# A change to a kernel

A Trainium2 kernel in raw Bass. Each change is traced through the code before it is run; then its result is given, and at the end why.

## The inputs

From the reference program:

~~~python
D_MODEL = 1024
BATCH = 1
SEQ = 128
DEPTH = 1
DEC_BATCH = 1
DEC_SEQ = 1024
PAST_LEN = 128
GRID_W = 64
D_FOURIER = 512
N_FOURIER_GROUPS = 8
FOURIER_GROUP = D_FOURIER // N_FOURIER_GROUPS
D_RWKV = D_MODEL - D_FOURIER
HEAD_SIZE = 64
N_RWKV_HEADS = D_RWKV // HEAD_SIZE
DECAY_LORA = 64
ICLR_LORA = 64
GATE_LORA = 128
D_RWKV_IN = 3 * D_RWKV + 2 * DECAY_LORA + 2 * ICLR_LORA + GATE_LORA
D_IN = D_FOURIER + D_RWKV_IN
D_FF = 2816
N_MOD = 9
RMS_EPS = 1e-6
GN_EPS = 64e-5
kernel_name = 'hybrid_fnet_rwkv7_diffusion_step'
_drawn_inputs = setup_inputs
def setup_inputs(seed: int = 0) -> dict:
    key = jax.random.key(seed)
    ks = jax.random.split(key, 32)
    f32 = jnp.float32
    def nrm(k, shape, s):
        return jax.random.normal(k, shape, f32) * s
    def unif(k, shape, lo, hi):
        return jax.random.uniform(k, shape, f32, lo, hi)
    L = DEPTH
    st_shape = (DEC_BATCH, DEPTH, N_RWKV_HEADS, HEAD_SIZE, HEAD_SIZE)
    return {
        'x_prompt': nrm(ks[0], (BATCH, SEQ, D_MODEL), 1.0),
        'x_sample': nrm(ks[1], (DEC_BATCH, DEC_SEQ, D_MODEL), 1.0),
        'state_fwd': nrm(ks[2], st_shape, 0.5),
        'state_bwd': nrm(ks[3], st_shape, 0.5),
        'c': nrm(ks[4], (DEC_BATCH, D_MODEL), 1.0),
        'c_ctx': nrm(ks[5], (D_MODEL,), 1.0),
        'w_mod': nrm(ks[6], (L, D_MODEL, N_MOD * D_MODEL), 0.5 * D_MODEL ** -0.5),
        'b_mod': nrm(ks[7], (L, N_MOD * D_MODEL), 0.02),
        'norm_g': 1.0 + nrm(ks[8], (L, 3, D_MODEL), 0.05),
        'ffn_w_gate': nrm(ks[9], (L, 2, D_MODEL, D_FF), D_MODEL ** -0.5),
        'ffn_w_up': nrm(ks[10], (L, 2, D_MODEL, D_FF), D_MODEL ** -0.5),
        'ffn_w_down': nrm(ks[11], (L, 2, D_FF, D_MODEL), D_FF ** -0.5),
        'w_in': nrm(ks[12], (L, D_MODEL, D_IN), D_MODEL ** -0.5),
        'shift_mu': unif(ks[13], (L, D_RWKV_IN), 0.2, 0.8),
        'decay_w0': unif(ks[14], (L, 2, D_RWKV), -6.0, -1.0),
        'decay_w2': nrm(ks[15], (L, 2, DECAY_LORA, D_RWKV), 0.5 * DECAY_LORA ** -0.5),
        'iclr_a0': nrm(ks[16], (L, 2, D_RWKV), 0.1),
        'iclr_a2': nrm(ks[17], (L, 2, ICLR_LORA, D_RWKV), 0.5 * ICLR_LORA ** -0.5),
        'gate_g2': nrm(ks[18], (L, GATE_LORA, D_RWKV), GATE_LORA ** -0.5),
        'k_k': 0.85 + nrm(ks[19], (L, D_RWKV), 0.05),
        'k_a': 1.0 + nrm(ks[20], (L, D_RWKV), 0.05),
        'r_k': nrm(ks[21], (L, D_RWKV), 0.1),
        'ln_x_w': 1.0 + nrm(ks[22], (L, D_RWKV), 0.05),
        'ln_x_b': nrm(ks[23], (L, D_RWKV), 0.02),
        'w_out': nrm(ks[24], (L, D_MODEL, D_MODEL), D_MODEL ** -0.5),
        'final_norm': 1.0 + nrm(ks[25], (D_MODEL,), 0.05),
    }
def setup_inputs(seed=0):
    import zlib
    import numpy as np
    out = dict(_drawn_inputs(seed))
    spreads = {}
    factors = {'state_fwd': 8.0, 'state_bwd': 8.0, 'ln_x_w': 8.0, 'ln_x_b': 34.479}
    for name, (base, spread) in spreads.items():
        noise = np.random.default_rng([zlib.crc32(name.encode()), seed]).standard_normal(out[name].shape)
        drawn = base * np.exp(spread * noise) if base else spread * noise
        out[name] = jnp.asarray(drawn.astype(out[name].dtype))
    for name, factor in factors.items():
        out[name] = (out[name] * factor).astype(out[name].dtype)
    return out
~~~

## The kernel

This version passes the check below. Parts that the changes do not touch are left out, as marked.

~~~python
from contextlib import ExitStack
from itertools import count
import numpy as np
import concourse.bass as bass
from concourse import mybir
ALU = mybir.AluOpType
ACT = mybir.ActivationFunctionType
F32 = mybir.dt.float32
F32R = mybir.dt.float32r
BF16 = mybir.dt.bfloat16
P = 128
D = 1024
KD = D // P
TS = 1024
TP = 128
T = TS + TP
NT = T // P
NC = 3
CW = T // NC
# ... lines 20 to 22 left out
GROUPS = FF // P // 2
# ... lines 24 to 31 left out
RMS_EPS = 1e-6
# ... lines 33 to 38 left out
C_ID, C_MASK, C_ONE, C_BLK, C_CLS = 0, 128, 384, 512, 640
# ... lines 40 to 61 left out
class Steps:
    def __init__(self, sem, names):
        self.sem, self.names, self.n = sem, list(names), 0
        self.count = {name: i + 1 for i, name in enumerate(self.names)}
        assert len(self.count) == len(self.names)
    def did(self, name, ins):
        assert self.names[self.n] == name, (self.names[self.n], name)
        self.n += 1
        ins.then_inc(self.sem, 1)
    def wait(self, eng, name):
        eng.wait_ge(self.sem, self.count[name])
class Stage:
    def __init__(self, nc):
        self.nc, self.sems, self.ctx = nc, [], ExitStack()
    def sem(self, name):
        s = self.ctx.enter_context(self.nc.semaphore(name))
        self.sems.append(s)
        return s
# ... lines 80 to 99 left out
        lo, hi = max(a, c * CW), min(b, (c + 1) * CW)
# ... lines 101 to 109 left out
        pe_t = Steps(pe_s, ["prm", "bias"] + [f"x{n}" for n in range(2 * NT)])
        dve_t = Steps(dve_s, ["prm", "bias"] + [f"x{n}" for n in range(0, 2 * NT, 2)])
        act_t = Steps(act_s, [f"x{n}" for n in range(1, 2 * NT, 2)])
        rows = [(io["c"], "c"), (io["c_ctx"].rearrange("(a n) -> a n", a=1), "c_ctx"),
                (io["norm_g"].rearrange("l i n -> (l i) n"), "norm_g"),
                (io["final_norm"].rearrange("(a n) -> a n", a=1), "final_norm"), (io["shift_mu"], "shift_mu"),
                (io["decay_w0"].rearrange("l i n -> (l i) n"), "w0"), (io["iclr_a0"].rearrange("l i n -> (l i) n"), "a0"),
                (io["k_k"], "k_k"), (io["k_a"], "k_a"), (io["r_k"], "r_k"), (io["ln_x_w"], "ln_w"), (io["ln_x_b"], "ln_b")]
# ... lines 118 to 167 left out
def mod_stage(nc, io, sb):
    SLOTS = 3
    with Stage(nc) as st, nc.psum_tensor("md_ps", [P, 4, 512], F32) as ps, \
# ... lines 171 to 173 left out
        c_zero, c_ready, summed, copied = st.sem("c_zero"), st.sem("c_ready"), st.sem("summed"), st.sem("copied")
        turned, quad_copied, own, done = st.sem("turned"), st.sem("quad_copied"), st.sem("own"), st.sem("done")
        wsrc = io["w_mod"].rearrange("l (k p) n -> p (l k) n", p=P)
        with st.block() as block:
# ... lines 178 to 190 left out
            def _(act):
                act.wait_ge(c_zero, 1)
                for s, name in enumerate(("c", "c_ctx")):
                    at, n = PRM[name]
# ... lines 195 to 215 left out
            def _(dve):
# ... lines 217 to 241 left out
                at, n = PRM["norm_g"]
                steps.did("sc", dve.tensor_scalar(mv[:, :, 1, :], mv[:, :, 1, :], 1.0, None, ALU.add))
                steps.wait(dve, "sc")
                for i in range(3):
                    m = mod[:, (3 * i + 1) * KD:(3 * i + 2) * KD, :]
                    last = dve.tensor_tensor(m, m, sb["prm"][:, at + i * KD:at + (i + 1) * KD].unsqueeze(2)
                                             .to_broadcast([P, KD, 2]), ALU.mult)
                steps.did("g", last)
# ... lines 250 to 269 stand in the diff
            return self.sb["prm"][:, at:at + 1]
        return self.sb["mod"][:, (3 * self.i + 1) * KD + k, s:s + 1]
    def shift(self, k, s):
# ... lines 273 to 339 stand in the diff
                                                                     rstd, ALU.mult, ALU.mult))
                continue
# ... lines 342 to 355 stand in the diff
    x = sb["x"]
    with Stage(nc) as st, nc.psum_tensor(f"ff_ps{f}", [P, 8, 512], F32) as ps, \
            nc.sbuf_tensor(f"ff_raw{f}", [P, RAW, D], F32) as raw, nc.sbuf_tensor(f"ff_whi{f}", [P, UNITS, D], F32R) as w_hi, \
            nc.sbuf_tensor(f"ff_wlo{f}", [P, UNITS, D], F32R) as w_lo, \
            nc.sbuf_tensor(f"ff_s{f}", [P, 4, CW], F32) as buf, nc.sbuf_tensor(f"ff_n{f}", [P, 2, T], F32) as tmp, \
            nc.sbuf_tensor(f"ff_uhi{f}", [P, 2, T], F32R) as hid_hi, nc.sbuf_tensor(f"ff_ulo{f}", [P, 2, T], F32R) as hid_lo, \
# ... lines 362 to 368 stand in the diff
        gate_free, up_free, down_free = st.sem("gate_free"), st.sem("up_free"), st.sem("down_free")
        hid_hi_s, hid_lo_s = st.sem("hid_hi_s"), st.sem("hid_lo_s")
        TILES, DOWNS = 2 * NC, NC * KD
        def unit_src(g, u):
            if u in (D0, D1):
                return io["ffn_w_down"][0, f, bass.ds((g * 2 + (u - D0)) * P, P), :]
# ... lines 375 to 379 left out
        with st.block() as block:
            @block.sync
            def _(sp):
                for u in range(RAW):
                    sp.dma_start(unit_dst(raw, u, u), unit_src(0, u)).then_inc(raw_in[u], 16)
                def rest(g):
                    for u in range(RAW, UNITS):
                        sp.wait_ge(w_lo_s, g * UNITS + (u - RAW + 1))
                        sp.dma_start(unit_dst(raw, u, u % RAW), unit_src(g, u)).then_inc(raw_in[u % RAW], 16)
                with sp.Fori(0, GROUPS - 1) as g:
                    rest(g)
                    for u in range(RAW):
                        sp.wait_ge(w_lo_s, g * UNITS + (u + RAW + 1))
                        sp.dma_start(unit_dst(raw, u, u), unit_src(g + 1, u)).then_inc(raw_in[u], 16)
# ... lines 394 to 404 stand in the diff
                            if c == 0:
                                pe.wait_ge(w_lo_s, g * UNITS + (u + 1))
                            pe.wait_ge(free, g * TILES + (t + 1))
                            for k in range(KD):
                                ks = slice(k * P, (k + 1) * P)
                                last = mm3(pe, ps[:, base + t % 2, 0:CW], w_hi[:, u, ks], w_lo[:, u, ks],
                                           h_hi[:, k, cols], h_lo[:, k, cols], k == 0, k == KD - 1)
                            last.then_inc(done, 1)
                    for n in range(DOWNS):
                        c, o = n // KD, n % KD
                        if n == 0:
                            pe.wait_ge(w_lo_s, g * UNITS + UNITS)
                        if o == 0:
                            pe.wait_ge(hid_lo_s, g * TILES + (NC + c + 1))
                        pe.wait_ge(down_free, g * DOWNS + (n + 1))
                        for m in range(2):
                            os = slice(o * P, (o + 1) * P)
                            cols = slice(c * CW, (c + 1) * CW)
# ... lines 423 to 432 stand in the diff
                def split(g, u):
                    act.wait_ge(raw_in[u % RAW], (g * 2 + (u // RAW + 1)) * 16)
                    act.activation(w_hi[:, u, :], raw[:, u % RAW, :], ACT.Copy).then_inc(w_hi_s, 1)
                def hidden(g, t):
                    act.wait_ge(gate_done, g * TILES + (t + 1))
                    act.wait_ge(up_free, g * TILES + (t + 1))
                    act.activation(silu[:, t % 2, :], ps[:, t % 2, 0:CW], ACT.Silu).then_inc(gate_free, 1)
                    m, c = t // NC, t % NC
                    act.wait_ge(up_free, g * TILES + (t + 3))
# ... lines 442 to 466 stand in the diff
            @block.vector
            def _(dve):
                dve.sem_inc(up_free, 2)
                def split(g, u):
                    dve.wait_ge(w_hi_s, g * UNITS + (u + 1))
                    dve.tensor_tensor(w_lo[:, u, :], raw[:, u % RAW, :], w_hi[:, u, :].bitcast(F32), ALU.subtract)\
                       .then_inc(w_lo_s, 1)
                def hidden(g, t):
                    m, c = t // NC, t % NC
                    dve.wait_ge(gate_free, g * TILES + (t + 3))
                    dve.wait_ge(up_done, g * TILES + (t + 1))
                    dve.tensor_tensor(hid[:, t % 2, :], ps[:, 2 + t % 2, 0:CW], silu[:, t % 2, :], ALU.mult)\
                       .then_inc(up_free, 1)
                    dve.wait_ge(hid_hi_s, g * TILES + (t + 1))
                    dve.tensor_tensor(hid_lo[:, m, c * CW:(c + 1) * CW], hid[:, t % 2, :],
                                      hid_hi[:, m, c * CW:(c + 1) * CW].bitcast(F32), ALU.subtract).then_inc(hid_lo_s, 1)
                def update(g, n):
                    c, o = n // KD, n % KD
                    dve.wait_ge(down_done, g * DOWNS + (n + 1))
                    for s, a, b in parts(c):
                        xs = x[:, o, c * CW + a:c * CW + b]
                        last = dve.scalar_tensor_tensor(xs, ps[:, 4 + n % 4, a:b],
                                                        sb["mod"][:, (3 * (2 * f) + 2) * KD + o, s:s + 1], xs,
# ... lines 490 to 516 stand in the diff
def project_stage(nc, io, sb, h_hi, h_lo, zd, u):
    RAW = 2
    with Stage(nc) as st, nc.psum_tensor("pj_ps", [P, 8, 512], F32) as ps, \
            nc.sbuf_tensor("pj_raw", [P, RAW, D], F32) as raw, nc.sbuf_tensor("pj_whi", [P, 2, D], F32R) as w_hi, \
# ... lines 521 to 527 stand in the diff
        z_copied, shifted, own, mu_s, z_free = st.sem("z_copied"), st.sem("shifted"), st.sem("own"), st.sem("mu_s"), st.sem("z_free")
        wsrc = io["w_in"][0].rearrange("(k p) n -> p k n", p=P)
        NU = NP
        PAIRS, LAST = NZ // 2, NZ - 1
        ADDS = 6
        TILES = NZ + NU
# ... lines 534 to 537 left out
        with st.block() as block:
            @block.sync
            def _(sp):
# ... lines 541 to 554 left out
                for n in range(2 * AHEAD, NZ):
                    store(n, n % 2)
                    if n + 4 < TILES:
                        sp.wait_ge(w_lo_s, n + 3)
                        load(sp, n + 4, n % 2)
                sp.wait_ge(z_out[0], 16 * (PAIRS + 1))
# ... lines 561 to 580 stand in the diff
                    tile(n, n % 2)
            @block.scalar
            def _(act):
                act.sem_inc(chunk_free, 2 * NC)
                def z_tile(i, b):
                    act.wait_ge(z_free, i + 1)
                    for c in range(NC):
                        act.wait_ge(chunk_done, i * NC + (c + 1))
                        act.activation(z[:, b, c * CW:(c + 1) * CW], ps[:, 4 * b + c, 0:CW], ACT.Copy).then_inc(chunk_free, 1)
# ... lines 590 to 601 stand in the diff
                        upper(i * 2 + b + 2, b, (i + 2) * 16)
                for n in range(2 * PAIRS, TILES):
# ... lines 604 to 613 left out
            def _(dve):
                dve.sem_inc(z_free, 2)
                at, _n = PRM["shift_mu"]
# ... lines 617 to 625 left out
                def lower(i, b):
                    dve.wait_ge(w_hi_s, i + 1)
                    dve.tensor_tensor(w_lo[:, b, :], raw[:, b, :], w_hi[:, b, :].bitcast(F32), ALU.subtract).then_inc(w_lo_s, 1)
                def z_tile(i, b, stored):
# ... lines 630 to 641 left out
                    for n, (dst, src, j) in enumerate(adds):
                        dve.wait_ge(own, i * ADDS + (n + 1))
                        ins = dve.scalar_tensor_tensor(dst, src, m[:, j:j + 1], dst, ALU.mult, ALU.add)
                        if n < ADDS - 1:
                            ins.then_inc(own, 1)
                        else:
# ... lines 648 to 659 stand in the diff
                with dve.Fori(1, PAIRS) as i:
                    for b in range(2):
                        z_tile(i * 2 + b, b, i * 16)
                        lower(i * 2 + (b + 2), b)
                z_tile(LAST, LAST % 2, 16 * PAIRS)
                for n in range(2 * PAIRS + 2, TILES):
                    lower(n, n % 2)
def fourier_stage(nc, io, sb, u, md):
    H = TS // 2
    HT = H // P
    with Stage(nc) as st, nc.psum_tensor("fo_ps", [P, 8, 512], F32) as ps, \
            nc.sbuf_tensor("fo_f", [P, 2, 256], F32) as feat, nc.sbuf_tensor("fo_eo", [P, 2, NP, H], F32) as eo, \
            nc.sbuf_tensor("fo_t", [P, HT, 2, NP, P], F32) as f, nc.sbuf_tensor("fo_fp", [P, NP, 256], F32) as fp, \
# ... lines 673 to 679 left out
        pe_t = Steps(st.sem("pe_s"), ["p0", "p1", "h"] + TOK + ["prompt", "mid"] + [f"{n}{j}" for j in range(NP) for n in "SC"])
        dve_t = Steps(st.sem("dve_s"), ["zero", "first", "e", "o"] + [n for n in TOK if n[0] == "e"] + ["mid"] +
                      [f"{n}{j}" for j in range(NP) for n in ("plus", "minus")])
        act_t = Steps(st.sem("act_s"), ["p0", "p1", "h"] + [n for n in TOK if n[0] == "o"] + ["prompt"] +
                      [f"S{j}" for j in range(NP)])
        with st.block() as block:
# ... lines 686 to 698 left out
            def _(pe):
# ... lines 700 to 708 left out
                for n, name in enumerate(TOK):
                    a, t = n // HT, n % HT
                    bank = (3 + n) % 8
# ... lines 712 to 748 left out
                dve_t.did("first", dve.tensor_copy(eo[:, 0, :, 0:1], u[:, :, 0:1]))
# ... lines 750 to 796 left out
        act_t = Steps(st.sem("act_s"), [f"m{k}" for k in range(KD)] + [f"w{o}" for o in range(KD)])
        dve_t = Steps(st.sem("dve_s"), [f"m{k}" for k in range(KD)] + ["w0", "w1"] +
                      [n for o in range(KD) for n in [f"x{o}_{c}" for c in range(NC)] + [f"w{o + 2}"] * (o + 2 < KD)])
        pe_t = Steps(st.sem("pe_s"), [f"o{o}_{c}" for o in range(KD) for c in range(NC)])
# ... lines 801 to 845 left out
                def lower(o):
                    act_t.wait(dve, f"w{o}")
                    dve_t.did(f"w{o}", dve.tensor_tensor(w_lo[:, o % 2, :], raw[:, o % 2, :],
                                                         w_hi[:, o % 2, :].bitcast(F32), ALU.subtract))
# ... lines 850 to 862 left out
    def __init__(self, nc, ctx):
        def sbuf(name, shape, dt=F32):
            return ctx.enter_context(nc.sbuf_tensor("rw_" + name, shape, dt))
        self.lora = sbuf("lora", [P, 3, T])
        self.reset = sbuf("reset", [P, T], BF16)
        self.w2, self.a2, self.g2 = sbuf("w2", [P, P]), sbuf("a2", [P, P]), sbuf("g2", [P, P])
        self.pp = sbuf("pp", [P, 10])
        self.pn = sbuf("pn", [P, 10])
        self.kk = sbuf("kk", [P, T])
        self.sq = sbuf("sq", [P, T])
        self.bonus = sbuf("bonus", [P, T])
        self.inv = sbuf("inv", [P, 2 * NT])
        self.rkv = sbuf("rkv", [P, 3, T])
        self.ar = sbuf("ar", [P, 2, 2, T])
        self.bk = sbuf("bk", [P, 2, NCH, 2, HS])
        self.gr = sbuf("gr", [P, 2, 2, NCH, 2 * HS])
        self.bt = sbuf("bt", [P, 2, NCH, P])
        self.sv = sbuf("sv", [P, 2, 2, NCH, HS])
        wt = sbuf("wt", [P, 2, 2, NCH, HS])
        self.wt = wt[0:HS]
        self.work = sbuf("work", [P, 6144])
        self.pc = sbuf("pc", [P, 2, NCH])
        self.m = sbuf("m", [P, 2, 2, HS])
        self.mp = sbuf("mp", [P, 2, HS])
        self.m0 = sbuf("m0", [P, 2, HS])
        self.st = sbuf("st", [P, 2, HS])
        w = wt[:, :, :, :, :].rearrange("p d h c n -> p (d h c n)")
        g = self.gr[:, :, :, :, :].rearrange("p d h c n -> p (d h c n)")
        self.sw, self.ai = [[w[:, n * T:(n + 1) * T] for n in (m, m + 1)] for m in (0, 2)]
        self.e1, self.e2 = [[g[:, n * T:(n + 1) * T] for n in (m, m + 1)] for m in (0, 2)]
# ... lines 893 to 898 left out
        last = pe.matmul(ps[:, 2 * t:2 * t + 2], x[:, t * P:(t + 1) * P], sb["cst"][:, C_BLK:C_BLK + P:HS],
                         start=True, stop=True)
# ... lines 901 to 903 left out
        last = pe.matmul(ps[:, t * P:(t + 1) * P], wide[:, (c * NC + t) * P:(c * NC + t + 1) * P],
                         sb["cst"][:, C_ID:C_ID + P], start=True, stop=True)
# ... lines 906 to 928 left out
    def __init__(self, st, io, sb, rw, zd, p, ps):
        self.io, self.sb, self.rw, self.zd, self.p, self.ps = io, sb, rw, zd, p, ps
        self.z_in, self.w_in = [st.sem(f"z_in{n}") for n in range(3)], [st.sem(f"w_in{n}") for n in range(2)]
        self.pe_t = Steps(st.sem("prep_pe"), self.ITEMS)
        self.act_t = Steps(st.sem("prep_act"), ["kraw", "sq"] + [x for i in range(NCH) for x in self.act_names(i)])
        self.dve_t = Steps(st.sem("prep_dve"), ["pn", "ka1"] + [x for i in range(NCH) for x in self.dve_names(i)])
# ... lines 935 to 944 left out
        return (self.act_t if name[0] in "wa" else self.dve_t)
# ... lines 946 to 948 left out
        rw, cols = self.rw, bass.ds(self.p * P, P)
# ... lines 950 to 952 left out
        for dst, name, sem in ((rw.w2, "decay_w2", self.w_in[0]), (rw.a2, "iclr_a2", self.w_in[1])):
            sp.dma_start(dst[:, :], self.io[name][0].rearrange("d i n -> (d i) n")[:, cols]).then_inc(sem, 16)
    def pe(self, pe, i):
        rw = self.rw
        for name in self.items(i):
            n = self.ITEMS.index(name)
            if n >= 2:
                before = self.ITEMS[n - 2]
                self.of(before).wait(pe, before)
            bank = self.ps[:, n % 2, :]
            if name == "ss":
                self.act_t.wait(pe, "sq")
                last = head_sums(pe, self.sb, bank, rw.sq[:, :])
            else:
                c = int(name[-1])
                if name[0] in "wa":
                    d, which = int(name[1]), "wa".index(name[0])
                    rows = slice(HS * d, HS * d + HS)
                    pe.wait_ge(self.w_in[which], 16)
                    last = pe.matmul(bank[:, 0:CW], (rw.w2, rw.a2)[which][rows, :], rw.lora[rows, which, c * CW:(c + 1) * CW],
                                     start=True, stop=True)
                else:
                    self.dve_t.wait(pe, "wide")
                    last = spread(pe, self.sb, bank, rw.sq[:, :], c)
            self.pe_t.did(name, last)
# ... lines 978 to 1066 left out
        act_t = Steps(st.sem("act_s"), ["P0", "iP0", "P1", "iP1", "Pp0", "Pp1"])
        dve_t = Steps(st.sem("dve_s"), ["pp"] + [f"{n}{d}" for d in range(2) for n in ("pc", "R", "Lp", "B", "K")] +
                      ["A0", "A1", "bonus"])
# ... lines 1070 to 1118 left out
        pe_t = Steps(st.sem("pe_s"), [x for n in range(2 * NG) for x in ([f"g{n}", f"b{n}"] + [f"v{n}"] * (n < NG))] + ["m0"])
        dve_t = Steps(st.sem("dve_s"), [f"g{n}" for n in range(2 * NG)] + ["m0"])
        act_t = Steps(st.sem("act_s"), [x for n in range(2 * NG) for x in ([f"b{n}"] + [f"v{n}"] * (n < NG))])
# ... lines 1122 to 1194 left out
        tmp = work[0:2 * U, 0:2048].rearrange("p (b i j) -> p b i j", b=2, i=B)
# ... lines 1196 to 1282 left out
        at = rw.bk[0:HS, :, :, :, :].rearrange("p d c b n -> p d c (b n)")
        NB = 2 * U // 8
        pe_t = Steps(st.sem("pe_s"), ["f0", "f1", "w0", "w1"] + [f"z{n}" for n in range(NB)] + [f"u{n}" for n in range(NB)] +
                     [f"a{n}" for n in range(6)])
        dve_t = Steps(st.sem("dve_s"), ["f0", "w0"] + [f"z{n}" for n in range(0, NB, 2)] + [f"u{n}" for n in range(0, NB, 2)] +
                      [f"a{n}" for n in range(0, 6, 2)])
        act_t = Steps(st.sem("act_s"), ["f1", "w1"] + [f"z{n}" for n in range(1, NB, 2)] + [f"u{n}" for n in range(1, NB, 2)] +
                      [f"a{n}" for n in range(1, 6, 2)])
        both = lambda n: dve_t if n % 2 == 0 else act_t
        first = lambda d: slice(0, B) if d == 0 else slice(B, HS)
# ... lines 1293 to 1382 left out
        pe_t = Steps(st.sem("pe_s"), [x for i in range(NCH) for x in (f"S{i}_0", f"S{i}_1", f"M{i}_0", f"Y{i}_0", f"M{i}_1", f"Y{i}_1")] +
                     ["st0", "st1"])
        dve_t = Steps(st.sem("dve_s"), ["zero"] + [x for i in range(NCH) for x in
                                                   [f"S{i}_0", f"S{i}_1"] + [f"M{i}_0", f"M{i}_1"]])
        act_t = Steps(st.sem("act_s"), [f"Y{i}_{d}" for i, d in SD] + ["st0", "st1"])
# ... lines 1388 to 1491 left out
def rw_finish(nc, sb, rw, md, p):
    y, yb, wide, c2 = (rw.work[:, n * T:(n + 1) * T] for n in range(4))
    b3 = lambda t: t.rearrange("p (c n) -> p c n", c=NC)
    pp = lambda n: rw.pp[:, PP[n]:PP[n] + 1]
    inv = rw.mp[:, 0, 0:2 * NT]
    with Stage(nc) as st, nc.psum_tensor(fresh("p_ps"), [P, 8, 512], F32) as ps:
        lo, hi = ps[:, 0:3, 0:CW], ps[:, 3:6, 0:CW]
        pe_t = Steps(st.sem("pe_s"), ["mean", "gate", "var", "rstd"])
# ... lines 1500 to 1565 left out
def mixer(nc, io, sb, zd, md):
    with nc.sbuf_tensor("mx_u", [P, NP, T], F32) as u:
        with nc.sbuf_tensor("h1_hi", [P, KD, T], F32R) as h_hi, nc.sbuf_tensor("h1_lo", [P, KD, T], F32R) as h_lo:
            project_stage(nc, io, sb, h_hi, h_lo, zd, u)
        fourier_stage(nc, io, sb, u, md)
# ... lines 1571 to 1610 stand in the diff
                    sp.wait_ge(copied[0], t + 1)
                    sp.wait_ge(copied[1], t + 1)
                    dst = io["y_sample"][0, t * P:(t + 1) * P, :] if t * P < TS else io["y_prompt"][0, :, :]
                    sp.dma_start(dst, rows[:, t % 4, :]).then_inc(stored[t % 4], 16)
                for n in range(4):
                    sp.wait_ge(stored[n], 16 * len(range(n, NT, 4)))
def program(nc, io, upto=99):
    with ExitStack() as ctx:
        def keep(name, shape, dt=F32):
            return ctx.enter_context(nc.sbuf_tensor(name, shape, dt))
# ... lines 1621 to 1625 left out
        with nc.sbuf_tensor("x", [P, KD, T], F32) as x:
# ... lines 1627 to 1629 left out
            with nc.sbuf_tensor("h0_hi", [P, KD, T], F32R) as h_hi, nc.sbuf_tensor("h0_lo", [P, KD, T], F32R) as h_lo:
# ... lines 1631 to 1634 left out
        with nc.sbuf_tensor("x_again", [P, KD, T], F32) as x:
# ... lines 1636 to 1638 left out
            if upto >= 3:
                with nc.sbuf_tensor("h2_hi", [P, KD, T], F32R) as h_hi, nc.sbuf_tensor("h2_lo", [P, KD, T], F32R) as h_lo:
# ... lines 1641 to 1659 left out
~~~

## The check

Each version is built for the chip and then run in the instruction-level simulator with its race detector on. The run must end, and the outputs must be finite and agree with the reference within bounds. A version can fail by a data race, a semaphore race, a deadlock, NaN or inf, wrong values, a read of memory that it has not written, or a refusal by the build. The simulator fills memory that was never written with NaN and refuses most reads of bytes that still belong to an earlier tile. The race detector takes semaphore waits and drains, with what follows from them, as order. Queue order serves between TensorE's matmuls and transposes, except in the row-tile case below; on another engine it does not order a compute instruction's write after an earlier compute instruction's read, whatever the distance. It also counts as data races, when nothing orders them, two engines on one PSUM bank and 32-partition quadrant, reads included; two matmuls from different row tiles of one tiling mode into one bank and quadrant; and two Pool instructions in which different Q7 cores both read or both write the same 16 partitions, the cores being counted from each operand's start partition. A wait on an engine's compute instruction covers its earlier compute instructions. Most reads of SBUF or PSUM bytes last written under another tensor's name are refused, padding included.

## Change 1, to the kernel above

~~~diff
--- before.py
+++ after.py
@@ -250,20 +250,34 @@
                 steps.did("h0", dve.tensor_scalar(mv[:, 0, 2, :], mv[:, 0, 2, :], 0.5, None, ALU.mult))
                 steps.did("h2", dve.tensor_scalar(mv[:, 2, 2, :], mv[:, 2, 2, :], 0.5, None, ALU.mult))
 class Norm:
-    def __init__(self, st, sb, i, h_hi, h_lo, tmp, inv, ps, banks):
-        self.sb, self.i, self.h_hi, self.h_lo, self.tmp, self.inv, self.ps, self.banks = \
-            sb, i, h_hi, h_lo, tmp, inv, ps, banks
-        ck = [(c, k) for c in range(NC) for k in range(KD)]
+    def __init__(self, st, sb, i, h_hi, h_lo, tmp, inv, ps, stats, banks):
+        self.sb, self.i, self.h_hi, self.h_lo, self.inv, self.ps, self.stats, self.banks = \
+            sb, i, h_hi, h_lo, inv, ps, stats, banks
+        self.sq, self.nrm, self.acc = tmp
         self.final = h_lo is None
-        self.pe_t = Steps(st.sem("norm_pe"), ["sum"] + [f"wide{c}" for c in range(NC)])
-        self.act_t = Steps(st.sem("norm_act"), [f"sq{k}" for k in range(KD)] + ["sqrt"] +
-                           [f"hi{c}_{k}" for c, k in ck if not self.final])
-        names = []
-        for c in range(NC):
-            names += [x for k in range(KD) for x in ([f"n{c}_{k}"] + ([f"lo{c}_{k - 1}"] if k else []))]
-            names += [f"lo{c}_{KD - 1}"]
-        self.dve_t = Steps(st.sem("norm_dve"), [f"acc{k}" for k in range(1, KD)] + ["ms", "inv", "wide"] +
-                           [n for n in names if n[0] == "n" or not self.final])
+        self.pe_t = Steps(st.sem("norm_pe"), [f"{n}{c}" for c in range(NC) for n in ("sum", "wide")])
+        self.act_t = Steps(st.sem("norm_act"), [
+            *self.names("sq", 0, 0, KD), *self.names("sq", 1, 0, KD // 2), "sqrt0", *self.names("sq", 1, KD // 2, KD),
+            *self.hi(0, 0, 3), "sqrt1", *self.hi(0, 3, KD),
+            *[x for k in range(4) for x in (*self.names("sq", 2, 2 * k, 2 * k + 2), *self.hi(1, k, k + 1))],
+            *self.hi(1, 4, 6), "sqrt2", *self.hi(1, 6, KD), *self.hi(2, 0, KD)])
+        self.dve_t = Steps(st.sem("norm_dve"), [
+            *self.names("acc", 0, 1, KD), *self.names("acc", 1, 1, KD // 2), "ms0", *self.names("acc", 1, KD // 2, KD),
+            "inv0", "wide0", *self.chunk(0, 0, 2), "ms1", *self.chunk(0, 2, 4), "inv1", *self.chunk(0, 4, 5), "wide1",
+            *self.chunk(0, 5, KD + 1),
+            *[x for k in range(4) for x in (*self.names("acc", 2, max(1, 2 * k), 2 * k + 2), *self.chunk(1, k, k + 1))],
+            *self.chunk(1, 4, 6), "ms2", *self.chunk(1, 6, 7), "inv2", *self.chunk(1, 7, 8), "wide2",
+            *self.chunk(1, 8, KD + 1), *self.chunk(2, 0, KD + 1)])
+    @staticmethod
+    def names(name, c, first, last):
+        return [f"{name}{c}_{k}" for k in range(first, last)]
+    def hi(self, c, first, last):
+        return [] if self.final else self.names("hi", c, first, last)
+    def chunk(self, c, first, last):
+        out = []
+        for k in range(first, last):
+            out += [f"n{c}_{k}"] * (k < KD) + [f"lo{c}_{k - 1}"] * (k > 0 and not self.final)
+        return out
     def scale(self, k, s):
         if self.final:
             at = PRM["final_norm"][0] + k
@@ -273,67 +287,105 @@
         return self.sb["mod"][:, 3 * self.i * KD + k, s:s + 1]
     def ready(self, eng, c):
         self.dve_t.wait(eng, f"n{c}_{KD - 1}" if self.final else f"lo{c}_{KD - 1}")
-    def temp(self, c, k):
+    def temp(self, t, c, k):
         n = (c * KD + k) % 3
-        return self.tmp[1][:, n * CW:(n + 1) * CW]
-    def bank(self, c):
-        return self.banks[(c + 1) % len(self.banks)]
-    def pe(self, pe):
-        self.dve_t.wait(pe, f"acc{KD - 1}")
-        for t in range(NT):
-            last = pe.matmul(self.ps[:, self.banks[0], t:t + 1], self.tmp[2][:, t * P:(t + 1) * P],
-                             self.sb["cst"][:, C_ONE:C_ONE + 1], start=True, stop=True)
-        self.pe_t.did("sum", last)
-        self.dve_t.wait(pe, "wide")
-        for c in range(NC):
-            if c >= len(self.banks):
-                self.dve_t.wait(pe, f"n{c - len(self.banks)}_{KD - 1}")
+        return t[:, n * CW:(n + 1) * CW]
+    def pe(self, pe, c):
+        for c in ((0, 1), (2, ), ())[c]:
+            self.dve_t.wait(pe, f"acc{c}_{KD - 1}")
+            for t in range(NC):
+                last = pe.matmul(self.ps[:, self.stats, c * NC + t:c * NC + t + 1],
+                                 self.acc[:, (c * NC + t) * P:(c * NC + t + 1) * P],
+                                 self.sb["cst"][:, C_ONE:C_ONE + 1], start=True, stop=True)
+            self.pe_t.did(f"sum{c}", last)
+            self.dve_t.wait(pe, f"wide{c}")
             for t in range(NC):
                 at = (c * NC + t) * P
-                last = pe.matmul(self.ps[:, self.bank(c), t * P:(t + 1) * P], self.tmp[0][:, at:at + P],
+                last = pe.matmul(self.ps[:, self.banks[c], t * P:(t + 1) * P], self.acc[:, at:at + P],
                                  self.sb["cst"][:, C_ID:C_ID + P], start=True, stop=True)
             self.pe_t.did(f"wide{c}", last)
-    def act_squares(self, act):
-        for k in range(KD):
-            if k >= 2:
-                self.dve_t.wait(act, f"acc{max(k - 2, 1)}")
-            self.act_t.did(f"sq{k}", act.activation(self.tmp[k % 2], self.sb["x"][:, k, :], ACT.Square))
-    def act_sqrt(self, act):
-        self.dve_t.wait(act, "ms")
-        self.act_t.did("sqrt", act.activation(self.inv[:, :], self.inv[:, :], ACT.Sqrt))
+    def act_squares(self, act, c, first, last):
+        for k in range(first, last):
+            if c or k >= 3:
+                n, kk = divmod(c * KD + k - 3, KD)
+                self.dve_t.wait(act, f"acc{n}_{max(kk, 1)}")
+            self.act_t.did(f"sq{c}_{k}", act.activation(self.temp(self.sq, c, k), self.sb["x"][:, k, c * CW:(c + 1) * CW],
+                                                        ACT.Square))
+    def act_sqrt(self, act, c):
+        self.dve_t.wait(act, f"ms{c}")
+        inv = self.inv[:, c * NC:(c + 1) * NC]
+        self.act_t.did(f"sqrt{c}", act.activation(inv, inv, ACT.Sqrt))
+    def act_head(self, act):
+        self.act_squares(act, 0, 0, KD)
+        self.act_squares(act, 1, 0, KD // 2)
+        self.act_sqrt(act, 0)
+        self.act_squares(act, 1, KD // 2, KD)
     def act_chunk(self, act, c):
         for k in range(KD):
+            if c == 0 and k == 3:
+                self.act_sqrt(act, 1)
+            if c == 1 and k < 4:
+                self.act_squares(act, 2, 2 * k, 2 * k + 2)
+            if c == 1 and k == 6:
+                self.act_sqrt(act, 2)
+            if self.final:
+                continue
             self.dve_t.wait(act, f"n{c}_{k}")
             for s, a, b in parts(c):
-                last = act.activation(self.h_hi[:, k, c * CW + a:c * CW + b], self.temp(c, k)[:, a:b],
+                last = act.activation(self.h_hi[:, k, c * CW + a:c * CW + b], self.temp(self.nrm, c, k)[:, a:b],
                                       ACT.Identity, bias=self.shift(k, s))
             self.act_t.did(f"hi{c}_{k}", last)
-    def dve_sums(self, dve):
-        for k in range(1, KD):
-            self.act_t.wait(dve, f"sq{k}")
+    def dve_sums(self, dve, c, first, last):
+        acc = self.acc[:, c * CW:(c + 1) * CW]
+        for k in range(max(first, 1), last):
+            self.act_t.wait(dve, f"sq{c}_{k}")
             if k > 1:
-                self.dve_t.wait(dve, f"acc{k - 1}")
-            self.dve_t.did(f"acc{k}", dve.tensor_tensor(self.tmp[2], self.tmp[0] if k == 1 else self.tmp[2],
-                                                        self.tmp[k % 2], ALU.add))
-        self.pe_t.wait(dve, "sum")
-        self.dve_t.did("ms", dve.tensor_scalar(self.inv[:, :], self.ps[:, self.banks[0], 0:NT], RMS_EPS, None, ALU.add))
-    def dve_wide(self, dve):
-        self.act_t.wait(dve, "sqrt")
-        self.dve_t.did("inv", dve.reciprocal(self.inv[:, :], self.inv[:, :]))
-        self.dve_t.wait(dve, "inv")
-        self.dve_t.did("wide", dve.tensor_copy(self.tmp[0].rearrange("p (t n) -> p t n", t=NT),
-                                               self.inv[:, :].unsqueeze(2).to_broadcast([P, NT, P])))
+                self.dve_t.wait(dve, f"acc{c}_{k - 1}")
+            self.dve_t.did(f"acc{c}_{k}", dve.tensor_tensor(acc, self.temp(self.sq, c, 0) if k == 1 else acc,
+                                                            self.temp(self.sq, c, k), ALU.add))
+    def dve_mean(self, dve, c):
+        self.pe_t.wait(dve, f"sum{c}")
+        cols = slice(c * NC, (c + 1) * NC)
+        self.dve_t.did(f"ms{c}", dve.tensor_scalar(self.inv[:, cols], self.ps[:, self.stats, cols], RMS_EPS, None, ALU.add))
+    def dve_inverse(self, dve, c):
+        self.act_t.wait(dve, f"sqrt{c}")
+        inv = self.inv[:, c * NC:(c + 1) * NC]
+        self.dve_t.did(f"inv{c}", dve.reciprocal(inv, inv))
+    def dve_widen(self, dve, c):
+        self.dve_t.wait(dve, f"inv{c}")
+        self.dve_t.did(f"wide{c}", dve.tensor_copy(
+            self.acc[:, c * CW:(c + 1) * CW].rearrange("p (t n) -> p t n", t=NC),
+            self.inv[:, c * NC:(c + 1) * NC].unsqueeze(2).to_broadcast([P, NC, P])))
+    def dve_head(self, dve):
+        self.dve_sums(dve, 0, 1, KD)
+        self.dve_sums(dve, 1, 1, KD // 2)
+        self.dve_mean(dve, 0)
+        self.dve_sums(dve, 1, KD // 2, KD)
+        self.dve_inverse(dve, 0)
+        self.dve_widen(dve, 0)
     def dve_chunk(self, dve, c):
         def lower(k):
             self.act_t.wait(dve, f"hi{c}_{k}")
             for s, a, b in parts(c):
                 cols = slice(c * CW + a, c * CW + b)
-                last = dve.scalar_tensor_tensor(self.h_lo[:, k, cols], self.temp(c, k)[:, a:b],
+                last = dve.scalar_tensor_tensor(self.h_lo[:, k, cols], self.temp(self.nrm, c, k)[:, a:b],
                                                 self.shift(k, s), self.h_hi[:, k, cols].bitcast(F32), ALU.add, ALU.subtract)
             self.dve_t.did(f"lo{c}_{k}", last)
-        self.pe_t.wait(dve, f"wide{c}")
-        rstd, x = self.ps[:, self.bank(c), 0:CW], self.sb["x"]
-        for k in range(KD):
+        rstd, x = self.ps[:, self.banks[c], 0:CW], self.sb["x"]
+        extra = {(0, 2): (self.dve_mean, 1), (0, 4): (self.dve_inverse, 1), (0, 5): (self.dve_widen, 1),
+                 (1, 6): (self.dve_mean, 2), (1, 7): (self.dve_inverse, 2), (1, 8): (self.dve_widen, 2)}
+        for k in range(KD + 1):
+            if (c, k) in extra:
+                what, n = extra[c, k]
+                what(dve, n)
+            if c == 1 and k < 4:
+                self.dve_sums(dve, 2, 2 * k, 2 * k + 2)
+            if k == KD:
+                if not self.final:
+                    lower(KD - 1)
+                continue
+            if k == 0:
+                self.pe_t.wait(dve, f"wide{c}")
             if self.final:
                 cols = slice(c * CW, (c + 1) * CW)
                 self.dve_t.did(f"n{c}_{k}", dve.scalar_tensor_tensor(self.h_hi[:, k, cols], x[:, k, cols], self.scale(k, 0),
@@ -342,14 +394,11 @@
             if c * KD + k >= 3:
                 self.dve_t.wait(dve, "lo{}_{}".format(*divmod(c * KD + k - 3, KD)))
             for s, a, b in parts(c):
-                last = dve.scalar_tensor_tensor(self.temp(c, k)[:, a:b],
-                                                x[:, k, c * CW + a:c * CW + b], self.scale(k, s), rstd[:, a:b],
-                                                ALU.mult, ALU.mult)
+                last = dve.scalar_tensor_tensor(self.temp(self.nrm, c, k)[:, a:b], x[:, k, c * CW + a:c * CW + b],
+                                                self.scale(k, s), rstd[:, a:b], ALU.mult, ALU.mult)
             self.dve_t.did(f"n{c}_{k}", last)
             if k:
                 lower(k - 1)
-        if not self.final:
-            lower(KD - 1)
 def ffn_stage(nc, io, sb, f, h_hi, h_lo):
     UNITS, RAW = 6, 3
     G0, U0, G1, U1, D0, D1 = range(UNITS)
@@ -362,7 +411,8 @@
             nc.sbuf_tensor(f"ff_inv{f}", [P, NT], F32) as inv:
         silu, hid = buf[:, 0:2, :], buf[:, 2:4, :]
         norm = Norm(st, sb, 2 * f, h_hi, h_lo,
-                    [tmp[:, 0, :], buf[:, :, :].rearrange("p n c -> p (n c)")[:, 0:T], tmp[:, 1, :]], inv, ps, (4, 5, 6, 7))
+                    [tmp[:, 0, :], buf[:, :, :].rearrange("p n c -> p (n c)")[:, 0:T], tmp[:, 1, :]], inv, ps, 4,
+                    (5, 6, 7))
         raw_in = [st.sem(f"raw_in{n}") for n in range(RAW)]
         w_hi_s, w_lo_s = st.sem("w_hi_s"), st.sem("w_lo_s")
         gate_done, up_done, down_done = st.sem("gate_done"), st.sem("up_done"), st.sem("down_done")
@@ -394,11 +444,12 @@
                 rest(GROUPS - 1)
             @block.tensor
             def _(pe):
-                def group(g):
+                def group(g, first):
                     for t in range(TILES):
                         m, c = t // NC, t % NC
                         cols = slice(c * CW, (c + 1) * CW)
-                        if m == 0:
+                        if first and m == 0:
+                            norm.pe(pe, c)
                             norm.ready(pe, c)
                         for which, base, free, done in ((G0, 0, gate_free, gate_done), (U0, 2, up_free, up_done)):
                             u = which + 2 * m
@@ -423,10 +474,9 @@
                             last = mm3(pe, ps[:, 4 + n % 4, 0:CW], w_hi[:, D0 + m, os], w_lo[:, D0 + m, os],
                                        hid_hi[:, m, cols], hid_lo[:, m, cols], m == 0, m == 1)
                         last.then_inc(down_done, 1)
-                norm.pe(pe)
-                with pe.Fori(0, GROUPS - 1) as g:
-                    group(g)
-                group(GROUPS - 1)
+                group(0, True)
+                with pe.Fori(1, GROUPS) as g:
+                    group(g, False)
             @block.scalar
             def _(act):
                 act.sem_inc(gate_free, 2)
@@ -442,25 +492,27 @@
                     act.wait_ge(down_free, g * DOWNS + 4)
                     act.activation(hid_hi[:, m, c * CW:(c + 1) * CW], hid[:, t % 2, :], ACT.Copy).then_inc(hid_hi_s, 1)
                 def group(g, last):
-                    for m in range(2):
-                        for c in range(NC):
-                            hidden(g, m * NC + c)
-                        if not last:
-                            act.wait_ge(up_done, g * TILES + NC * (m + 1))
-                            split(g + 1, G0 + 2 * m)
-                            split(g + 1, U0 + 2 * m)
+                    for t in range(TILES):
+                        hidden(g, t)
+                        if t == NC - 1:
+                            act.wait_ge(up_done, g * TILES + NC)
+                            split(g, D0)
+                            split(g, D1)
+                        if t == NC + 1 and not last:
+                            split(g + 1, G0)
+                            split(g + 1, U0)
                     if not last:
-                        act.wait_ge(down_done, g * DOWNS + DOWNS)
-                        split(g + 1, D0)
-                        split(g + 1, D1)
-                norm.act_squares(act)
+                        act.wait_ge(up_done, g * TILES + TILES)
+                        split(g + 1, G1)
+                        split(g + 1, U1)
+                norm.act_head(act)
                 split(0, G0)
-                norm.act_sqrt(act)
+                norm.act_chunk(act, 0)
                 split(0, U0)
-                for c in range(NC):
-                    norm.act_chunk(act, c)
-                for u in range(2, UNITS):
-                    split(0, u)
+                norm.act_chunk(act, 1)
+                split(0, G1)
+                norm.act_chunk(act, 2)
+                split(0, U1)
                 with act.Fori(0, GROUPS - 1) as g:
                     group(g, False)
                 group(GROUPS - 1, True)
@@ -490,27 +542,28 @@
                                                         ALU.mult, ALU.add)
                     last.then_inc(down_free, 1)
                 def group(g, last):
-                    for m in range(2):
-                        for c in range(NC):
-                            hidden(g, m * NC + c)
-                        if not last:
-                            split(g + 1, G0 + 2 * m)
-                            split(g + 1, U0 + 2 * m)
+                    for t in range(TILES):
+                        hidden(g, t)
+                        if t == NC - 1:
+                            split(g, D0)
+                            split(g, D1)
+                        if t == NC + 1 and not last:
+                            split(g + 1, G0)
+                            split(g + 1, U0)
                     for n in range(DOWNS):
                         update(g, n)
-                    if not last:
-                        split(g + 1, D0)
-                        split(g + 1, D1)
-                norm.dve_sums(dve)
+                        if n in (7, 15) and not last:
+                            split(g + 1, G1 if n == 7 else U1)
+                norm.dve_head(dve)
                 split(0, G0)
-                norm.dve_wide(dve)
+                norm.dve_chunk(dve, 0)
                 split(0, U0)
-                for c in range(NC):
-                    norm.dve_chunk(dve, c)
+                norm.dve_chunk(dve, 1)
+                split(0, G1)
+                norm.dve_chunk(dve, 2)
+                split(0, U1)
                 norm.ready(dve, NC - 1)
                 dve.sem_inc(down_free, 4)
-                for u in range(2, UNITS):
-                    split(0, u)
                 with dve.Fori(0, GROUPS - 1) as g:
                     group(g, False)
                 group(GROUPS - 1, True)
@@ -521,7 +574,7 @@
             nc.sbuf_tensor("pj_wlo", [P, 2, D], F32R) as w_lo, nc.sbuf_tensor("pj_z", [P, 2, T], F32) as z, \
             nc.sbuf_tensor("pj_zo", [P, 2, T], F32) as zo, nc.sbuf_tensor("pj_mu", [P, NZ, 7], F32) as mu, \
             nc.sbuf_tensor("pj_n", [P, 3, T], F32) as tmp, nc.sbuf_tensor("pj_inv", [P, NT], F32) as inv:
-        norm = Norm(st, sb, 1, h_hi, h_lo, [tmp[:, n, :] for n in range(3)], inv, ps, (3, 7))
+        norm = Norm(st, sb, 1, h_hi, h_lo, [tmp[:, n, :] for n in range(3)], inv, ps, 6, (7, 3, 5))
         raw_in = [st.sem(f"raw_in{n}") for n in range(RAW)]
         z_out = [st.sem(f"z_out{n}") for n in range(2)]
         w_hi_s, w_lo_s, chunk_done, chunk_free = st.sem("w_hi_s"), st.sem("w_lo_s"), st.sem("chunk_done"), st.sem("chunk_free")
@@ -561,20 +614,23 @@
                 sp.wait_ge(z_out[1], 16 * PAIRS)
             @block.tensor
             def _(pe):
-                def tile(i, b):
-                    pe.wait_ge(w_lo_s, i + 1)
+                def tile(i, b, first=False):
                     for c in range(NC):
                         cols = slice(c * CW, (c + 1) * CW)
-                        if b == 0:
+                        if first:
+                            norm.pe(pe, c)
                             norm.ready(pe, c)
+                        if c == 0:
+                            pe.wait_ge(w_lo_s, i + 1)
                         pe.wait_ge(chunk_free, i * NC + (c + 1))
                         for k in range(KD):
                             ks = slice(k * P, (k + 1) * P)
                             last = mm3(pe, ps[:, 4 * b + c, 0:CW], w_hi[:, b, ks], w_lo[:, b, ks],
                                        h_hi[:, k, cols], h_lo[:, k, cols], k == 0, k == KD - 1)
                         last.then_inc(chunk_done, 1)
-                norm.pe(pe)
-                with pe.Fori(0, PAIRS) as i:
+                tile(0, 0, True)
+                tile(1, 1)
+                with pe.Fori(1, PAIRS) as i:
                     for b in range(2):
                         tile(i * 2 + b, b)
                 for n in range(2 * PAIRS, TILES):
@@ -590,12 +646,12 @@
                 def upper(i, b, count):
                     act.wait_ge(raw_in[b], count)
                     act.activation(w_hi[:, b, :], raw[:, b, :], ACT.Copy).then_inc(w_hi_s, 1)
-                norm.act_squares(act)
+                norm.act_head(act)
                 upper(0, 0, 16)
-                norm.act_sqrt(act)
+                norm.act_chunk(act, 0)
                 upper(1, 1, 16)
-                for c in range(NC):
-                    norm.act_chunk(act, c)
+                norm.act_chunk(act, 1)
+                norm.act_chunk(act, 2)
                 with act.Fori(0, PAIRS) as i:
                     for b in range(2):
                         z_tile(i * 2 + b, b)
@@ -648,12 +704,12 @@
                             ins.then_inc(shifted, 1)
                     dve.wait_ge(shifted, i + 1)
                     dve.sem_inc(z_free, 1)
-                norm.dve_sums(dve)
+                norm.dve_head(dve)
                 lower(0, 0)
-                norm.dve_wide(dve)
+                norm.dve_chunk(dve, 0)
                 lower(1, 1)
-                for c in range(NC):
-                    norm.dve_chunk(dve, c)
+                norm.dve_chunk(dve, 1)
+                norm.dve_chunk(dve, 2)
                 for b in range(2):
                     z_tile(b, b, None)
                     lower(b + 2, b)
@@ -1571,40 +1627,45 @@
 def out_stage(nc, io, sb, y):
     with Stage(nc) as st, nc.psum_tensor("ou_ps", [P, 8, 512], F32) as ps, nc.sbuf_tensor("ou_y", [P, 4, D], F32) as rows, \
             nc.sbuf_tensor("ou_n", [P, 3, T], F32) as tmp, nc.sbuf_tensor("ou_inv", [P, NT], F32) as inv:
-        norm = Norm(st, sb, 3, y, None, [tmp[:, n, :] for n in range(3)], inv, ps, (6, 7))
+        norm = Norm(st, sb, 3, y, None, [tmp[:, n, :] for n in range(3)], inv, ps, 4, (5, 6, 7))
         turned, stored = st.sem("turned"), [st.sem(f"stored{n}") for n in range(4)]
         copied = {0: st.sem("copied_dve"), 1: st.sem("copied_act")}
         with st.block() as block:
             @block.tensor
             def _(pe):
-                norm.pe(pe)
                 for n in range(2 * NT):
                     t, half = n // 2, n % 2
-                    norm.ready(pe, t // NC)
-                    if n >= 6:
-                        pe.wait_ge(copied[n % 2], (n - 6) // 2 + 1)
+                    if n % (2 * NC) == 0:
+                        norm.pe(pe, t // NC)
+                        norm.ready(pe, t // NC)
+                    if n >= 4:
+                        pe.wait_ge(copied[n % 2], (n - 4) // 2 + 1)
                     for k in range(4):
-                        last = pe.transpose(ps[:, n % 6, k * P:(k + 1) * P], y[:, half * 4 + k, t * P:(t + 1) * P],
+                        last = pe.transpose(ps[:, n % 4, k * P:(k + 1) * P], y[:, half * 4 + k, t * P:(t + 1) * P],
                                             sb["cst"][:, C_ID:C_ID + P])
                     last.then_inc(turned, 1)
-            def copy(eng, half, do):
-                for t in range(NT):
+            def copy(eng, half, c, do):
+                for t in range(c * NC, (c + 1) * NC):
                     eng.wait_ge(turned, 2 * t + half + 1)
                     if t >= 4:
                         eng.wait_ge(stored[t % 4], 16 * (t // 4))
-                    do(rows[:, t % 4, half * 512:(half + 1) * 512], ps[:, (2 * t + half) % 6, :]).then_inc(copied[half], 1)
+                    do(rows[:, t % 4, half * 512:(half + 1) * 512], ps[:, (2 * t + half) % 4, :]).then_inc(copied[half], 1)
             @block.vector
             def _(dve):
-                norm.dve_sums(dve)
-                norm.dve_wide(dve)
+                norm.dve_head(dve)
                 for c in range(NC):
                     norm.dve_chunk(dve, c)
-                copy(dve, 0, dve.tensor_copy)
+                    if c:
+                        copy(dve, 0, c - 1, dve.tensor_copy)
+                copy(dve, 0, NC - 1, dve.tensor_copy)
             @block.scalar
             def _(act):
-                norm.act_squares(act)
-                norm.act_sqrt(act)
-                copy(act, 1, lambda o, i: act.activation(o, i, ACT.Copy))
+                norm.act_head(act)
+                for c in range(NC):
+                    norm.act_chunk(act, c)
+                    if c:
+                        copy(act, 1, c - 1, lambda o, i: act.activation(o, i, ACT.Copy))
+                copy(act, 1, NC - 1, lambda o, i: act.activation(o, i, ACT.Copy))
             @block.sync
             def _(sp):
                 for t in range(NT):
~~~

### Trace

1. Hunks in order.
 - `Norm.__init__`: statistics split per chunk c=0..2; new `stats` bank; Steps lists interleave chunks.
 - Norm bodies: `sq` and `nrm` become three rotating CW slots, `acc` a T-wide row; `pe(pe, c)` issues chunks 0 and 1 on its first call and chunk 2 on its second.
 - `ffn_stage`: stats bank 4, wide banks 5,6,7; PE group 0 peeled; weight splits moved on ACT and DVE.
 - `project_stage`: stats 6, wide banks (7,3,5); tiles 0 and 1 peeled.
 - `out_stage`: stats 4, wide banks 5,6,7; transposes rotate over 4 banks instead of 6; copies interleaved with norm chunks.

2. Do the Steps lists match issue order? DVE, non-final, chunk 0: n0_0, n0_1, lo0_0, ms1, n0_2, lo0_1, n0_3, lo0_2, inv1, n0_4, lo0_3, wide1, and so on to lo0_7. `extra` places mean at (0,2), inverse at (0,4), widen at (0,5): equal. Chunk 1: acc2_1, n1_0; acc2_2, acc2_3, n1_1, lo1_0; then ms2 before n1_6, inv2 before n1_7, wide2 before lo1_7: equal. ACT: sqrt1 before hi0_3, sq2 pairs before hi1_0..3, sqrt2 before hi1_6: equal. For final, `hi` and `lo` are empty lists, and the code continues past them. No assertion fires.

3. Are the `sq` slots safe? sq0_3 waits acc0_1, which read slots 0 and 1. sq1_3 has index 8, hence acc1_1, which read sq1_0. sq2_7 waits acc2_4. Each rewritten slot has been consumed by the acc that is waited for. Head: sqrt0 needs ms0, which DVE issues after acc1_3; that needs sq1_3, issued before sqrt0. No cycle there.

4. Is the stats bank shared by PE and DVE? sum1 is written after `self.dve_t.wait(pe, f"wide{c}")` for c=0, which covers ms0; sum2 waits acc2_7, later than ms1. `dve_widen` overwrites `acc` only after ms waited on sum, so PE's read is over. Closed.

5. FFN: `nrm` overlays silu and hid. silu 0 is buf slot 0, last read by lo2_5; ACT's wait on n2_7 covers lo2_5, which itself waited hi2_5. silu 1 follows `up_free` at 3, a DVE increment after the whole norm. hid 0 is buf slot 2, read by lo2_7; `norm.ready(dve, NC - 1)` orders it. Down banks 4..7 open at `dve.sem_inc(down_free, 4)`, after that wait.

6. FFN weight splits. `split(g, D0)` follows up_done g*6+3; PE completes matmuls in program order, as the Trainium skill's TensorE page states, so group g-1's downs have finished reading D0. G0 and U0 of g+1 lie behind the same wait; G1 and U1 behind g*6+6. The split order G0,U0,G1,U1,D0,D1 still equals the w_lo_s indices. SP's loads: U1 waits 1, D0 waits 2, next G0 waits g*6+4: each is reached before ACT needs the slot. In the last group the next-group splits are skipped.

7. FFN progress for chunk 2: DVE at (1,6) waits sum2. PE reaches `norm.pe(pe, 1)` after tile t=0, which needs lo0_7, w_lo_s 2 and initial gate_free and up_free credits of 2. U0 is split between chunks 0 and 1, before DVE stops. PE passes; sum2 arrives. No hang in the FFN.

8. Project: tile 0 uses banks 0..2 and tile 1 banks 4..6, overlapping stats 6 and wide2 bank 5. PE writes tile 1 only after `norm.ready(pe, 2)`, lo2_7, behind every DVE read of those banks. At c=0, PE needs w_lo_s 1 (lower(0,0), before chunk 0) and chunk_free 1 (initial 6). sum2 follows at c=1 without help from ACT's z_tile. Closed.

9. Out stage, run by hand. PE n=0: `norm.pe(pe, 0)` issues sum0, wide0, sum1, wide1, then ready(0) is n0_7. n=0..3 transpose into banks 0..3. At n=4: `pe.wait_ge(copied[n % 2], (n - 4) // 2 + 1)` is copied[0] >= 1. `norm.pe(pe, 1)`, the only issuer of sum2, comes at n=6, since the guard is `n % (2 * NC) == 0` with NC=3.

10. Who raises copied[0]? DVE's loop: c=0 runs `dve_chunk(0)` with no copy, since `if c:` is false; c=1 runs all of `dve_chunk(1)` and only then `copy(dve, 0, 0, ...)`. Does `dve_chunk(1)` end without PE? At k=6 `extra` gives (dve_mean, 2), which begins `self.pe_t.wait(dve, "sum2")`. The norm_pe semaphore then stands at 4 (sum0, wide0, sum1, wide1), and sum2 is count 5. PE is at n=4 and cannot reach n=6.

11. Could another path break it? copied[0] is incremented only in `copy` with half 0, on DVE. ACT is in `act_chunk(1)` at k=6, waiting ms2, which DVE issues after sum2; its copy of half 1 is also behind that. SP waits copied[0] and copied[1] at 1. All four are stuck. The `final` branch does not skip `extra`, because the lookup stands ahead of it. Chunk 0 needs six transposes, n=0..5, but only four banks exist; with the former `n >= 6` the wait would first fall at n=6, though that too would stand after norm.pe there.

12. Is an earlier fault possible? Out-stage banks are otherwise sound: n and n-4 share a bank and a half, and `(2 * t + half) % 4` agrees. Transposes in 0..3 avoid stats 4 and wide 5..7. The operands are of the same kinds as before: GpSimd gets none, and each DVE instruction has at most one PSUM input. The program's lines that pass `y` are left out; the cycle does not rest on them.

13. Forecast: the ffn and project stages appear ordered and live. In the final stage PE at n=4 waits for DVE's first copy, while DVE waits for PE's sum2 placed at n=6. The cycle depends on no timing and should be met on every schedule, so a deadlock is expected first.

Verdict before the run: it deadlocks (chance of passing: 3 in 100).

### Result

The version deadlocked.

~~~text
DeadlockException: Deadlock detected!
simulate(): machine quiescent with 57 timeline(s) still parked — deadlock:
  core 0 I-11547: parked on SemWait { wait: SyncWait { sync_type: semaphore, id: 117, ant_name: Some("copied_dve"), wait_mode: sem_ge_imm, wait_value: Some(1), wait_reg: None }, receive_overhead_ns: 29 }
  core 0 I-11717: parked on SemWait { wait: SyncWait { sync_type: semaphore, id: 100, ant_name: Some("norm_pe"), wait_mode: sem_ge_imm, wait_value: Some(5), wait_reg: None }, receive_overhead_ns: 7 }
~~~

## Trying a fix

Steps 9 to 11 found it: the wait on `copied_dve` for 1 is PE at n=4, the wait on `norm_pe` for 5 is DVE's for sum2. The repair must issue chunk 2's statistics before PE first waits for a copy; only four transpose banks are free.

~~~diff
--- before.py
+++ after.py
@@ -1636,6 +1636,7 @@
                 for n in range(2 * NT):
                     t, half = n // 2, n % 2
+                    if n in (0, 4):
+                        norm.pe(pe, n // 4)
                     if n % (2 * NC) == 0:
-                        norm.pe(pe, t // NC)
                         norm.ready(pe, t // NC)
                     if n >= 4:
~~~

At n=4 PE now issues sum2 and wide2 first. Their waits, acc2_7 and wide2, need only wide1, sum2 and ACT's sqrt2, all reachable without a copy. DVE then finishes chunk 1 and copies t=0 to 2, enough for n=4 to 9; chunk 2 needs no further PE step. The `pe_t` order and the banks stay unchanged. The remaining risk is a race or value fault that the deadlock hid, perhaps in left-out lines; it weighs little. Chance of passing: 89 in 100.

The patched version passed the check.

The run confirms that the cycle is gone and that no second fault appears in simulation; it was not run on a chip. The patch cures the fault: chunk 2's statistics now stand ahead of transposes n=4 and 5 in PE's queue, where the change had placed them behind. "must issue" is too strong: earlier copies on DVE and ACT would also do. "need only" omits ACT's sq2_7, and "enough for n=4 to 9" needs ACT's copies for odd n.

## Why change 1 failed

The deciding rule comes from the code: each in-order queue waits for an increment that stands behind the other's wait, so neither arrives. Before the change, `norm.pe(pe)` stood ahead of the transpose loop, and DVE ran every norm chunk before its copies. No statistic then lay behind a wait for a copy.

A chip would be harmed too: the waits are real semaphore waits, and the Trainium skill's page on debugging hangs lists unsatisfiable semaphore waits as a cause of hangs.

The trace in hindsight. Steps 9, 10 and 11 decided it, and they hold. The value 4 of the semaphore in step 10 follows from the code, as does step 11's account of ACT held at ms2 and SP at `copied`; the two printed parks name neither. Step 3 misnames one number: sq1_3 has index 11, and 8 is the index three back, whose slot it reuses; the waits it draws, acc1_1 for sq1_3 and acc2_4 for sq2_7 (index 23, three back 20), are right. The "become" in step 1 is right for the squares only: the normalised values already rotated over three slots of `tmp[1]`, which also held the odd squares at full width, and the sum in `tmp[2]` was already T-wide. Step 1 leaves out that the widened inverse moved from `tmp[0]` to `acc`. The Steps orders of step 2 recount correctly. The patched version keeps the FFN and project lines, so in simulation it settles the open doubts of steps 4 to 8; it settles nothing about a chip. Step 12 left the unseen lines that pass `y` aside, and the result did not depend on them.

To carry over. When a consumer waits for other signals of the producer before its first copy, count the banks the producer can fill before it needs that copy, and check that by then it has issued every signal the consumer awaits ahead of the copy. Here four banks met six transposes per chunk.
